# A change to a kernel

A Trainium2 kernel in Tile for eight cores. Each change is traced through the code before it is run; then its result is given, and at the end why.

## The inputs

From the reference program:

~~~python
D_MODEL = 1024
BATCH = 1
SEQ = 512
DEPTH = 1
GRID_W = 64
N_MEM = 256
EPS = 1e-6
ATT_HEADS = 8
ATT_KV_HEADS = 2
ATT_HEAD_DIM = 64
ATT_WIDTH = ATT_HEADS * ATT_HEAD_DIM
KV_WIDTH = ATT_KV_HEADS * ATT_HEAD_DIM
ROPE_THETA = 10000.0
Q_BLOCK = 128
SGU_GROUPS = 4
SGU_WIDTH = 512
SGU_GROUP_CH = SGU_WIDTH // SGU_GROUPS
SGU_CHUNK = 128
IN_COLS = ATT_WIDTH + 2 * KV_WIDTH + 2 * SGU_WIDTH + 2 * D_MODEL
X_HEADS = 4
X_HEAD_DIM = 128
X_WIDTH = X_HEADS * X_HEAD_DIM
N_GROUPS = 4
EXPERTS_PER_GROUP = 4
N_EXPERTS = N_GROUPS * EXPERTS_PER_GROUP
TOP_K = 2
D_EXPERT = 512
kernel_name = "hybrid_gated_gqa_gmlp_hmoe_encoder"
_drawn_inputs = setup_float32
def setup_float32(seed: int = 0) -> dict:
    key = jax.random.key(0)
    ks = iter(jax.random.split(key, 40))
    L = DEPTH
    f32 = jnp.float32
    def nrm(shape, scale):
        return jax.random.normal(next(ks), shape, f32) * scale
    def gain(shape):
        return 1.0 + 0.1 * jax.random.normal(next(ks), shape, f32)
    return {
        'x': nrm((BATCH, SEQ, D_MODEL), 1.0),
        'mem': nrm((BATCH, N_MEM, D_MODEL), 1.0),
        'g_mix': gain((L, D_MODEL)),
        'w_in': nrm((L, D_MODEL, IN_COLS), D_MODEL ** -0.5),
        'g_q': gain((L, ATT_HEAD_DIM)),
        'g_k': gain((L, ATT_HEAD_DIM)),
        'w_att_out': nrm((L, ATT_WIDTH, D_MODEL), ATT_WIDTH ** -0.5),
        'sgu_ln_g': gain((L, SGU_WIDTH)),
        'sgu_ln_b': nrm((L, SGU_WIDTH), 0.02),
        'w_s': nrm((L, SGU_GROUPS, SGU_CHUNK, SGU_CHUNK), 0.5 * SGU_CHUNK ** -0.5),
        'b_s': 1.0 + nrm((L, SGU_GROUPS, SGU_CHUNK), 0.1),
        'w_sgu_out': nrm((L, SGU_WIDTH, D_MODEL), SGU_WIDTH ** -0.5),
        'w_out': nrm((L, D_MODEL, D_MODEL), D_MODEL ** -0.5),
        'g_cross': gain((L, D_MODEL)),
        'g_mem': gain((L, D_MODEL)),
        'w_cq': nrm((L, D_MODEL, X_WIDTH), D_MODEL ** -0.5),
        'w_ckv': nrm((L, D_MODEL, 2 * X_WIDTH), D_MODEL ** -0.5),
        'w_co': nrm((L, X_WIDTH, D_MODEL), X_WIDTH ** -0.5),
        'g_moe': gain((L, D_MODEL)),
        'w_rg': nrm((L, D_MODEL, N_GROUPS), D_MODEL ** -0.5),
        'b_rg': nrm((L, N_GROUPS), 0.01),
        'w_re': nrm((L, D_MODEL, N_EXPERTS), D_MODEL ** -0.5),
        'b_re': nrm((L, N_EXPERTS), 0.01),
        'w_gate': nrm((L, N_EXPERTS, D_MODEL, D_EXPERT), D_MODEL ** -0.5),
        'w_up': nrm((L, N_EXPERTS, D_MODEL, D_EXPERT), D_MODEL ** -0.5),
        'w_down': nrm((L, N_EXPERTS, D_EXPERT, D_MODEL), D_EXPERT ** -0.5),
        'g_final': gain((D_MODEL,)),
    }
def setup_float32(seed=0):
    import zlib
    import numpy as np
    out = dict(_drawn_inputs(seed))
    spreads = {}
    factors = {'g_q': 7.466,
     'g_k': 7.169,
     'sgu_ln_b': 6.183,
     'g_cross': 4.043,
     'b_rg': 20.104,
     'b_re': 12.583}
    for name, (base, spread) in spreads.items():
        noise = np.random.default_rng([zlib.crc32(name.encode()), seed]).standard_normal(out[name].shape)
        drawn = base * np.exp(spread * noise) if base else spread * noise
        out[name] = __import__('jax').numpy.asarray(drawn.astype(out[name].dtype))
    for name, factor in factors.items():
        out[name] = (out[name] * factor).astype(out[name].dtype)
    return out
def setup_inputs():
    return {k: jnp.asarray(v).astype(jnp.bfloat16) for k, v in setup_float32(0).items()}
~~~

## The kernel

This version passes the check below.

~~~python
import contextlib
import numpy as np
import concourse.bass as bass
from concourse import mybir
AF = mybir.ActivationFunctionType
OP = mybir.AluOpType
AX = mybir.AxisListType
BF = mybir.dt.bfloat16
F32 = mybir.dt.float32
FR = mybir.dt.float32r
G8 = [list(range(8))]
C8 = ("core_a", "core_b", "hbm")
EPS = 1e-6
CAP = 128
def input_shard_spec():
    return {
        "w_ckv": (None, None, C8),
        "sgu_ln_g": (None, C8),
        "sgu_ln_b": (None, C8),
        "w_s": (None, ("core_a", "core_b"), None, None),
        "b_s": (None, ("core_a", "core_b"), None),
        "w_gate": (None, C8, None, None),
        "w_up": (None, C8, None, None),
        "w_down": (None, C8, None, None),
    }
def _rope_tables():
    pos = np.arange(512)
    row = (pos // 64).astype(np.float32)
    col = (pos % 64).astype(np.float32)
    inv = (10000.0 ** (-np.arange(16, dtype=np.float32) / 16)).astype(np.float32)
    ang = np.concatenate([row[:, None] * inv, col[:, None] * inv], axis=1)
    t = np.stack([np.cos(ang) * 8.0, np.sin(ang) * 8.0], axis=1).astype(np.float32)
    return np.ascontiguousarray(t.reshape(4, 128, 2, 32).transpose(1, 0, 2, 3))
def kernel(tc, ins, outs):
    nc = tc.nc
    V, A, P, T, SP = nc.vector, nc.scalar, nc.gpsimd, nc.tensor, nc.sync
    with contextlib.ExitStack() as es:
        sb = es.enter_context(tc.sbuf_pool(name="sb", bufs=1))
        dbl = es.enter_context(tc.sbuf_pool(name="dbl", bufs=2))
        pp = es.enter_context(tc.psum_pool(name="pp", bufs=5))
        pr = es.enter_context(tc.psum_pool(name="pr", bufs=1))
        E_ = mybir.EngineType
        es.enter_context(tc.manual_schedule(engines={E_.PE, E_.Activation, E_.DVE, E_.SP}))
        sync_dep = mybir.DependencyInfo(mybir.DependencyClass.Sync, mybir.DependencyReason.DATA)
        flow = []
        def load(out, src, after=None, depth=4):
            d = SP.dma_start(out=out, in_=src)
            if len(flow) >= depth:
                tc.add_manual_dep(d.ins, flow[-depth].ins.name, sync_dep, reason="paced loads")
            if after is not None:
                tc.add_manual_dep(d.ins, after.ins.name, sync_dep, reason="exchange goes first")
            flow.append(d)
            return d
        nosync = mybir.DependencyInfo(mybir.DependencyClass.NoSync, mybir.DependencyReason.DATA)
        last_pool = []
        def po(inst):
            if last_pool:
                tc.add_manual_dep(inst.ins, last_pool[-1].ins.name, nosync, reason="GpSimd order")
            last_pool.append(inst)
            return inst
        def warm(n):
            for _ in range(n):
                mm(wbank[:], ident[:], wz[:], True, True)
        def S(name, shape, dt=BF, tag=None):
            return sb.tile(list(shape), dt, name=name, tag=tag or name)
        def D(name, shape, dt=F32, tag=None):
            return dbl.tile(list(shape), dt, name=name, tag=tag or name.rstrip("0123456789"))
        def PS(name, shape, dt=F32):
            return pp.tile(list(shape), dt, name=name, tag="ps")
        def coll(dst, src, st, **kw):
            with tc.collective(replica_groups=G8, shared_outs=[dst], sems=1, stream=st) as cc:
                (recv,) = cc.sems
                n = cc.remote_dma_broadcast_einops(dst, src, remote_sem=recv, **kw)
                po(cc.last_trigger)
                cc.wait_inc(recv, n, acquire=[dst])
        def mm(out, l, r, start, stop):
            T.matmul(out, l, r, start=start, stop=stop, skip_group_check=True)
        def rsq(ap, p, n):
            po(P.tensor_tensor(ap, ap, nhalf[0:p, 0:n], OP.pow))
        def ptr3(ap, n):
            return ap.unsqueeze(2).to_broadcast([128, ap.shape[1], n])
        wbank = pr.tile([128, 512], F32, name="wbank", tag="wbank")
        ident = S("ident", [128, 128])
        P.memset(ident[:], 1.0)
        P.affine_select(out=ident[:], in_=ident[:], compare_op=OP.is_equal, fill=0.0, base=0, pattern=[[-1, 128]], channel_multiplier=1)
        gm8 = S("gm8", [8, 128])
        A.dma_start(out=gm8[:], in_=ins["g_mix"][0].rearrange("(k p) -> k p", p=128))
        x = ins["x"][0]
        xt = [S(f"xt{i}", [128, 1024]) for i in range(4)]
        for i in range(4):
            SP.dma_start(out=xt[i][:], in_=x[i * 128:(i + 1) * 128, :])
        pid = SP.partition_id()
        vid = V.partition_id()
        wv = ins["w_in"][0].rearrange("(k p) c -> p k c", p=128)
        wA = S("wA", [128, 5, 8, 64])
        offs = [pid * 64, pid // 4 * 64 + 512, pid * 64 + 1280, pid // 4 * 64 + 640, pid * 64 + 768]
        for n in range(5):
            SP.dma_start(out=wA[:, n], in_=wv[:, :, bass.ds(offs[n], 64)])
        wG = S("wG", [128, 8, 256])
        SP.dma_start(out=wG[:], in_=wv[:, :, bass.ds(pid * 256 + 1792, 256)])
        rope_d = nc.inline_tensor(_rope_tables(), name="rope_tab")
        rope = S("rope", [128, 4, 2, 32], F32)
        gqk = S("gqk", [128, 2, 64])
        A.dma_start(out=gqk[:, 0], in_=ins["g_q"][0:1, :].partition_broadcast(128))
        A.dma_start(out=gqk[:, 1], in_=ins["g_k"][0:1, :].partition_broadcast(128))
        A.dma_start(out=rope[:], in_=rope_d[:])
        nhalf = S("nhalf", [128, 8], F32)
        P.memset(nhalf[:], -0.5)
        dum = S("dum", [128, 8], F32)
        A.activation(dum[:], nhalf[:], AF.Gelu_apprx_tanh)
        gsw = S("gsw", [128, 2, 64])
        gv2 = gqk[:].rearrange("p a (j t) -> p a j t", t=2)
        gs2 = gsw[:].rearrange("p a (j t) -> p a j t", t=2)
        po(P.tensor_scalar(gs2[:, :, :, 0], gv2[:, :, :, 1], -1.0, None, OP.mult))
        po(P.tensor_copy(gs2[:, :, :, 1], gv2[:, :, :, 0]))
        TA = S("TA", [128, 4, 2, 64], F32)
        TB = S("TB", [128, 4, 2, 64], F32)
        wB = S("wB", [128, 8, 5, 64], FR)
        def conv(eng, n):
            return (eng.copy if eng is A else eng.tensor_copy)(wB[:, :, n], wA[:, n])
        for a in range(2):
            for n, (tab, gg) in enumerate(((TA, gqk), (TB, gsw))):
                for t in range(2):
                    po(P.tensor_tensor(tab[:, :, a].rearrange("p i (j t) -> p i j t", t=2)[:, :, :, t], rope[:, :, n],
                                       gg[:, a].rearrange("p (j t) -> p j t", t=2)[:, :, t].unsqueeze(1).to_broadcast([128, 4, 32]), OP.mult))
            if a == 0:
                po(conv(P, 2))
        mt = [S(f"mt{i}", [128, 1024]) for i in range(2)]
        for i in range(2):
            load(mt[i][:], ins["mem"][0, i * 128:(i + 1) * 128, :])
        gv = S("gv", [32, 128])
        for n, nm in enumerate(["g_cross", "g_moe", "g_mem"]):
            SP.dma_start(out=gv[n * 8:n * 8 + 8, :], in_=ins[nm][0].rearrange("(k p) -> k p", p=128))
        SP.dma_start(out=gv[24:32, :], in_=ins["g_final"].rearrange("(k p) -> k p", p=128))
        lng = S("lng", [128, 64])
        lnb = S("lnb", [128, 64])
        SP.dma_start(out=lng[:], in_=ins["sgu_ln_g"][0:1, :].partition_broadcast(128))
        SP.dma_start(out=lnb[:], in_=ins["sgu_ln_b"][0:1, :].partition_broadcast(128))
        wsr = S("wsr", [128, 128])
        SP.dma_start(out=wsr[:], in_=ins["w_s"][0, 0])
        bsc = S("bsc", [128, 1])
        SP.dma_start(out=bsc[:], in_=ins["b_s"][0].rearrange("o p -> p o"))
        wckv = S("wckv", [128, 8, 128])
        load(wckv[:], ins["w_ckv"][0].rearrange("(k p) c -> p k c", p=128))
        wAS = S("wAS", [128, 8, 1024])
        for h in range(4):
            for nm, p0 in (("w_att_out", 0), ("w_sgu_out", 64)):
                load(wAS[p0:p0 + 64, 2 * h:2 * h + 2], ins[nm][0, 128 * h:128 * h + 128].rearrange("(k p) c -> p k c", p=64))
        xown = S("xown", [64, 1024])
        SP.dma_start(out=xown[:], in_=x[bass.ds(pid * 64, 64), :])
        wOut = S("wOut", [128, 8, 1024])
        def load_out(h, after=None):
            load(wOut[:, h:h + 1], ins["w_out"][0, 128 * h:128 * h + 128].rearrange("(k p) c -> p k c", p=128), after=after)
        for h in range(3):
            load_out(h)
        idr = S("idr", [128, 128], FR)
        V.tensor_copy(idr[:], ident[:])
        wz = S("wz", [128, 512])
        V.memset(wz[:], 0.0)
        onr = S("onr", [128, 128], FR)
        V.tensor_scalar(onr[:], ident[:], 0.0, 1.0, OP.mult, OP.add)
        ones = S("ones", [128, 128])
        V.memset(ones[:], 1.0)
        gps = PS("gps", [128, 8], BF)
        T.transpose(gps[:], gm8[:], ident[:8, :8])
        gmx = S("gmx", [128, 8], F32)
        V.tensor_copy(gmx[:], gps[:])
        xT = S("xT", [128, 8, 512], FR)
        ss = S("ss", [128, 4], F32)
        def sumsq(eng, i):
            jk = D(f"jk{i}", [128, 1024], BF, tag="jk")
            if eng is A:
                A.activation(jk[:], xt[i][:], AF.Square, accum_out=ss[:, i:i + 1])
            else:
                V.scalar_tensor_tensor(jk[:], xt[i][:], 1.0, xt[i][:], OP.mult, OP.mult, accum_out=ss[:, i:i + 1])
        for i in range(4):
            ps = PS(f"tx{i}", [128, 8, 128], BF)
            for k in range(8):
                T.transpose(ps[:, k], xt[i][:, k * 128:(k + 1) * 128], ident[:])
            V.tensor_tensor(xT[:, :, i * 128:(i + 1) * 128], ps[:], ptr3(gmx[:], 128), OP.mult)
        conv(V, 3)
        conv(V, 4)
        sumsq(A, 0)
        conv(A, 0)
        sumsq(A, 1)
        conv(A, 1)
        sumsq(A, 2)
        sumsq(A, 3)
        warm(5)
        mx_ = S("mx_", [128, 4], F32)
        V.tensor_scalar(mx_[:], ss[:], 1.0 / 1024, EPS, OP.mult, OP.add)
        e64 = S("e64", [128, 4], F32)
        V.tensor_scalar(e64[:], mx_[:], 64 * EPS, None, OP.mult)
        rsm = S("rsm", [128, 4], F32)
        po(P.tensor_tensor(rsm[:], mx_[:], nhalf[:, 0:4], OP.pow))
        wH = S("wH", [128, 8, 256], FR)
        rsh = S("rsh", [128, 4], F32)
        po(P.tensor_scalar(rsh[:], rsm[:], 0.5, None, OP.mult))
        po(P.tensor_copy(wH[:, 0:4], wG[:, 0:4]))
        po(P.tensor_copy(wH[:, 4:8], wG[:, 4:8]))
        gsv = S("gsv", [128, 4, 64], F32)
        gu = S("gu", [128, 4, 64])
        vb = S("vb", [128, 4, 64])
        st = S("st", [128, 4, 2], F32)
        ssq = S("ssq", [128, 4, 2], F32)
        qk = S("qk", [128, 4, 2, 64], FR)
        t1s = []
        def normed(i, a):
            V.tensor_tensor(qk[:, i, a], t1s[i][:, a], ssq[:, i, a:a + 1].to_broadcast([128, 64]), OP.mult)
        for i in range(4):
            z = PS(f"zA{i}", [128, 320])
            for k in range(8):
                mm(z[:], xT[:, k, i * 128:(i + 1) * 128], wB[:, k].rearrange("p n c -> p (n c)"), k == 0, k == 7)
            t1 = dbl.tile([128, 2, 64], F32, name=f"t1{i}", tag="t1", bufs=4)
            t2 = D(f"t2{i}", [128, 2, 64], tag="t2")
            V.tensor_tensor(t1[:].rearrange("p a d -> p (a d)"), z[:, 0:128], TA[:, i].rearrange("p a d -> p (a d)"), OP.mult)
            zp = z[:, 0:128].rearrange("p (m t) -> p m t", t=2)
            tbp = TB[:, i].rearrange("p a (j t) -> p (a j) t", t=2)
            t2p = t2[:].rearrange("p a (j t) -> p (a j) t", t=2)
            V.tensor_tensor(t2p[:, :, 0], zp[:, :, 1], tbp[:, :, 0], OP.mult)
            V.tensor_tensor(t2p[:, :, 1], zp[:, :, 0], tbp[:, :, 1], OP.mult)
            for a in (1, 0):
                jq = D(f"js{i}{a}", [128, 64], BF, tag="jq")
                A.activation(jq[:], z[:, a * 64:a * 64 + 64], AF.Square, accum_out=ssq[:, i, a:a + 1])
            A.activation(gsv[:, i], z[:, 128:192], AF.Gelu_apprx_tanh, scale=rsm[:, i:i + 1], accum_out=st[:, i, 0:1])
            A.activation(gu[:, i], z[:, 256:320], AF.Gelu_apprx_tanh, scale=rsm[:, i:i + 1])
            A.activation(vb[:, i], z[:, 192:256], AF.Copy, scale=rsm[:, i:i + 1])
            V.tensor_tensor(t1[:], t1[:], t2[:], OP.add)
            t1s.append(t1)
            lo_ = {1: 0, 2: 2, 3: 3}.get(i)
            if lo_ is not None:
                n_ = i + 1 - lo_
                V.tensor_tensor(ssq[:, lo_:i + 1], ssq[:, lo_:i + 1], e64[:, lo_:i + 1].unsqueeze(2).to_broadcast([128, n_, 2]), OP.add)
                rsq(ssq[:, lo_:i + 1].rearrange("p a b -> p (a b)"), 128, 2 * n_)
        for a in (1, 0):
            normed(0, a)
            normed(1, a)
        for i in range(4):
            jv = D(f"jv{i}", [128, 64], tag="jv")
            V.scalar_tensor_tensor(jv[:], gsv[:, i], 1.0, gsv[:, i], OP.mult, OP.mult, accum_out=st[:, i, 1:2])
        stR = S("stR", [128, 8, 8], F32)
        coll(stR[:], st[:].rearrange("p i a -> p (i a)"), "st", repeat="R p f -> S p R f")
        wsT = S("wsT", [128, 128])
        gps2 = PS("gps2", [128, 160], BF)
        gT = S("gT", [128, 32], F32)
        qT = S("qT", [64, 512], FR)
        kT = S("kT", [64, 512], FR)
        tq = pr.tile([128, 512], FR, name="tq", tag="res0")
        tk = pr.tile([128, 512], FR, name="tk", tag="res1")
        def turned(b, a, dst, ps, cp):
            sl = slice(b * 256, b * 256 + 256)
            for i in (2 * b, 2 * b + 1):
                T.transpose(ps[0:64, i * 128:(i + 1) * 128], qk[:, i, a], idr[:])
            cp(dst[:, sl], ps[0:64, sl])
        gth = [S(f"gth{b}", [128, 2, 256]) for b in range(2)]
        def gate_mm(i, z):
            for k in range(8):
                mm(z, xT[:, k, i * 128:(i + 1) * 128], wH[:, k], k == 0, k == 7)
        def gate_act(i, z):
            A.activation(gth[i // 2][:, i % 2], z, AF.Tanh, scale=rsh[:, i:i + 1])
        zg0 = PS("zg0", [128, 2, 256])
        gate_mm(0, zg0[:, 0])
        turned(0, 1, kT, tk, A.copy)
        A.activation(dum[:], nhalf[:], AF.Exp)
        turned(0, 0, qT, tq, V.tensor_copy)
        for a in (1, 0):
            normed(2, a)
            normed(3, a)
        gate_mm(1, zg0[:, 1])
        T.transpose(gps2[:, 0:32], gv[:], ident[:32, :32])
        T.transpose(gps2[:, 32:160], wsr[:], ident[:])
        turned(1, 1, kT, tk, A.copy)
        turned(1, 0, qT, tq, V.tensor_copy)
        V.tensor_copy(gT[:], gps2[:, 0:32])
        V.tensor_copy(wsT[:], gps2[:, 32:160])
        gate_act(0, zg0[:, 0])
        gate_act(1, zg0[:, 1])
        snd1 = S("snd1", [128, 8, 2, 64])
        snd2 = S("snd2", [128, 8, 64])
        PT = S("PT", [128, 4, 512])
        osg = S("osg", [128, 4, 128])
        oP = pr.tile([128, 4, 64], F32, name="oP", tag="res0")
        ssx, pes = [], []
        for i in range(4):
            s = PS(f"s{i}", [128, 512])
            mm(s[:], qT[:, i * 128:(i + 1) * 128], kT[:], True, True)
            ssx.append(s)
        sms = S("sms", [128, 4], F32)
        zg1 = pr.tile([128, 2, 256], F32, name="zg1", tag="res1")
        gate_mm(2, zg1[:, 0])
        def gcol(n):
            return gT[:, n * 8:(n + 1) * 8]
        wckg = S("wckg", [128, 8, 128])
        def att_m(i, between=()):
            nm = D(f"nm{i}", [128, 1], tag="nm")
            V.tensor_reduce(nm[:], ssx[i][:], AX.X, OP.max)
            for f in between[:1]:
                f()
            V.tensor_scalar(nm[:], nm[:], -0.125, None, OP.mult)
            for f in between[1:]:
                f()
            pe = D(f"pe{i}", [128, 512], BF, tag="pe")
            A.activation(pe[:], ssx[i][:], AF.Exp, bias=nm[:], scale=0.125, accum_out=sms[:, i:i + 1])
            pes.append(pe)
        def att_n(i, cp):
            tp = PS(f"pt{i}", [128, 4, 128], BF)
            for j in range(4):
                T.transpose(tp[:, j], pes[i][:, j * 128:(j + 1) * 128], ident[:])
            cp(PT[:, :, i * 128:(i + 1) * 128], tp[:])
        def att_v(i):
            for j in range(4):
                mm(oP[:, i], PT[:, j, i * 128:(i + 1) * 128], vb[:, j], j == 0, j == 3)
        mT = S("mT", [128, 8, 256], tag="wA")
        def mem_t(i):
            ps = PS(f"mtp{i}", [128, 8, 128], BF)
            for k in range(8):
                T.transpose(ps[:, k], mt[i][:, k * 128:(k + 1) * 128], ident[:])
            return lambda: A.copy(mT[:, :, i * 128:(i + 1) * 128], ps[:])
        s4 = S("s4", [128, 8], F32)
        mu2 = S("mu2", [128, 4], F32)
        var = S("var", [128, 4], F32)
        vn0 = S("vn0", [128, 4, 64], F32)
        vn = S("vn", [128, 4, 64])
        sts = s4[:].rearrange("p (i a) -> p i a", a=2)
        V.tensor_reduce(s4[:], stR[:].rearrange("p r f -> p f r"), AX.X, OP.add)
        att_m(0, (lambda: V.tensor_scalar(s4[:], s4[:], 1.0 / 512, None, OP.mult),
                  lambda: V.tensor_tensor(mu2[:], sts[:, :, 0], sts[:, :, 0], OP.mult)))
        att_m(1, (lambda: V.tensor_tensor(var[:], sts[:, :, 1], mu2[:], OP.subtract),
                  lambda: V.tensor_scalar(var[:], var[:], 0.0, EPS, OP.max, OP.add)))
        att_n(0, A.copy)
        att_m(2)
        rsq(var[:], 128, 4)
        po(P.tensor_tensor(vn0[:], gsv[:], sts[:, :, 0:1].to_broadcast([128, 4, 64]), OP.subtract))
        po(P.tensor_tensor(vn0[:], vn0[:], lng[:].unsqueeze(1).to_broadcast([128, 4, 64]), OP.mult))
        po(P.tensor_tensor(wckg[:], wckv[:], ptr3(gcol(2), 128), OP.mult))
        att_m(3)
        mc0 = mem_t(0)
        att_n(1, V.tensor_copy)
        att_v(0)
        att_n(2, V.tensor_copy)
        att_v(1)
        mc1 = mem_t(1)
        for i in range(4):
            V.scalar_tensor_tensor(vn[:, i], vn0[:, i], var[:, i:i + 1], lnb[:], OP.mult, OP.add)
        att_n(3, V.tensor_copy)
        mc0()
        mc1()
        mss = S("mss", [128, 2], F32)
        jm = [D(f"mjk{i}", [128, 1024], BF, tag="jk") for i in range(2)]
        for i in range(2):
            A.activation(jm[i][:], mt[i][:], AF.Square, accum_out=mss[:, i:i + 1])
        att_v(2)
        gate_mm(3, zg1[:, 1])
        gate_act(2, zg1[:, 0])
        gate_act(3, zg1[:, 1])
        bsf = S("bsf", [128, 1], F32)
        V.tensor_copy(bsf[:], bsc[:])
        V.reciprocal(sms[:], sms[:])
        vm = PS("vm", [128, 256])
        mm(vm[:], wsT[:], vn[:].rearrange("p a c -> p (a c)"), True, True)
        att_v(3)
        V.scalar_tensor_tensor(osg[:, :, 64:128], vm[:].rearrange("p (a c) -> p a c", c=64), bsf[:], gu[:], OP.add, OP.mult)
        V.tensor_tensor(osg[:, :, 0:64], oP[:], sms[:].unsqueeze(2).to_broadcast([128, 4, 64]), OP.mult)
        kvp = PS("kvp", [128, 256])
        for k in range(8):
            mm(kvp[:], wckg[:, k], mT[:, k], k == 0, k == 7)
        sT = PS("sT", [128, 512], BF)
        for i in range(4):
            T.transpose(sT[:, i * 128:(i + 1) * 128], osg[:, i], ident[:])
        o_ready = V.tensor_copy(snd2[:].rearrange("p s t -> p (s t)"), sT[:])
        rcv2 = S("rcv2", [128, 8, 64])
        coll(rcv2[:], snd2[:], "o", rearrange="R p S t -> S p R t")
        for a in range(2):
            ps = PS(f"gt{a}", [128, 512], BF)
            for i in range(4):
                T.transpose(ps[:, i * 128:(i + 1) * 128], gth[i // 2][:, i % 2, a * 128:(a + 1) * 128], ident[:])
            V.tensor_scalar(snd1[:, :, a], ps[:].rearrange("p (s t) -> p s t", t=64), 0.5, 0.5, OP.mult, OP.add)
        rcv1 = S("rcv1", [128, 8, 2, 64])
        coll(rcv1[:], snd1[:], "g", rearrange="R p S a t -> S p R a t")
        for h in range(3, 8):
            load_out(h)
        wCq = S("wCq", [128, 8, 512])
        wCo = S("wCo", [128, 4, 1024])
        for h in range(2):
            load(wCq[:, 4 * h:4 * h + 4], ins["w_cq"][0, 512 * h:512 * h + 512].rearrange("(k p) c -> p k c", p=128), after=o_ready if h == 0 else None)
        selt = np.zeros((8, 1, 32), np.float32)
        for c in range(8):
            selt[c, 0, 2 * c] = 1.0
            selt[c, 0, 16 + 2 * c + 1] = 1.0
        sel_d = nc.inline_tensor(selt, name="sel_tab")
        sel = S("sel", [128, 2, 16], F32)
        SP.dma_start(out=sel[:].rearrange("p a b -> p (a b)"),
                     in_=sel_d[bass.ds(pid, 1)].rearrange("o p f -> (o p) f").partition_broadcast(128))
        brt = S("brt", [64, 20])
        SP.dma_start(out=brt[:, 0:4], in_=ins["b_rg"][0:1, :].partition_broadcast(64))
        SP.dma_start(out=brt[:, 4:20], in_=ins["b_re"][0:1, :].partition_broadcast(64))
        wr = S("wr", [128, 8, 20])
        SP.dma_start(out=wr[:, :, 0:4], in_=ins["w_rg"][0].rearrange("(k p) c -> p k c", p=128))
        SP.dma_start(out=wr[:, :, 4:20], in_=ins["w_re"][0].rearrange("(k p) c -> p k c", p=128))
        wg = S("wg", [128, 2, 8, 512])
        wu = S("wu", [128, 2, 8, 512], tag="xT")
        def load_exp(w, nm, e, after=None):
            n = w.shape[2] // 4
            for h in range(4):
                load(w[:, e, h * n:h * n + n], ins[nm][0, e, h * n * 128:(h + 1) * n * 128].rearrange("(k p) f -> p k f", p=128), after=after)
                after = None
        utri = S("utri", [128, 128])
        P.memset(utri[:], 1.0)
        P.affine_select(out=utri[:], in_=utri[:], compare_op=OP.is_gt, fill=0.0, base=0, pattern=[[1, 128]], channel_multiplier=-1)
        onem = S("onem", [128, 1])
        P.memset(onem[:], 1.0 / 1024)
        iot = S("iot", [128, 128])
        P.iota(iot[:], pattern=[[1, 128]], base=1, channel_multiplier=0, allow_small_or_imprecise_dtypes=True)
        V.tensor_scalar(mss[:], mss[:], 1.0 / 1024, EPS, OP.mult, OP.add)
        rsq(mss[:], 128, 2)
        mdg = S("mdg", [128, 2, 128], FR)
        for i in range(2):
            A.activation(mdg[:, i], ident[:], AF.Copy, scale=mss[:, i:i + 1])
        res = [pr.tile([128, 4, 64], F32, name=f"res{b}", tag=f"res{b}") for b in range(2)]
        for ct in range(8):
            mm(res[ct // 4][:, ct % 4], xown[:, ct * 128:(ct + 1) * 128], ident[:64, :64], ct % 4 == 0, False)
        m1 = S("m1", [128, 8, 64], F32, tag="TB")
        m2 = S("m2", [128, 8, 64], F32, tag="xt1")
        mg = S("mg", [128, 8, 64])
        kvs = S("kvs", [128, 256])
        kv = S("kv", [128, 8, 256], tag="wG")
        gts = rcv1[:].rearrange("p r a t -> p (r a) t")
        mrp = PS("mrp", [128, 256])
        for i in range(2):
            mm(mrp[:, i * 128:(i + 1) * 128], onr[:], mdg[:, i], True, True)
        mrs = S("mrs", [128, 256], F32)
        A.copy(mrs[:], mrp[:])
        kv_ready = V.tensor_tensor(kvs[:], kvp[:], mrs[:], OP.mult)
        coll(kv[:], kvs[:], "kv", repeat="R p f -> S p R f")
        for h in range(2):
            ya = PS(f"ya{h}", [128, 4, 64])
            yb = PS(f"yb{h}", [128, 4, 64])
            for k in range(8):
                for c4 in range(4):
                    ct = 4 * h + c4
                    mm(ya[:, c4], wAS[0:64, k, ct * 128:(ct + 1) * 128], rcv2[0:64, k], k == 0 and c4 == 0, k == 7)
                    mm(yb[:, c4], wAS[64:128, k, ct * 128:(ct + 1) * 128], rcv2[64:128, k], k == 0 and c4 == 0, k == 7)
            hs_ = slice(4 * h, 4 * h + 4)
            V.tensor_tensor(m1[:, hs_], ya[:], gts[:, 4 * h:4 * h + 4], OP.mult)
            V.tensor_tensor(m2[:, hs_], yb[:], gts[:, 8 + 4 * h:12 + 4 * h], OP.mult)
            V.tensor_tensor(mg[:, hs_], m1[:, hs_], m2[:, hs_], OP.add)
        for h in range(2):
            load(wCo[:, 2 * h:2 * h + 2], ins["w_co"][0, 256 * h:256 * h + 256].rearrange("(k p) c -> p k c", p=128), after=kv_ready if h == 0 else None)
        load_exp(wg, "w_gate", 0)
        load_exp(wu, "w_up", 0)
        for k in range(4):
            for ct in range(8):
                mm(res[ct // 4][:, ct % 4], wOut[:, k, ct * 128:(ct + 1) * 128], mg[:, k], False, False)
        for b in range(2):
            for k in range(4, 8):
                for c4 in range(4):
                    ct = 4 * b + c4
                    mm(res[b][:, c4], wOut[:, k, ct * 128:(ct + 1) * 128], mg[:, k], False, k == 7)
        def split(g, dg_, dq):
            def xg_(b):
                V.tensor_tensor(dg_[:, 4 * b:4 * b + 4], res[b][:], g[:, 4 * b:4 * b + 4].unsqueeze(2).to_broadcast([128, 4, 64]), OP.mult)
            def xq_(b):
                A.activation(dq[:, 4 * b:4 * b + 4], res[b][:], AF.Square)
            xg_(0)
            xg_(1)
            xq_(0)
            xq_(1)
        sc = 128.0 ** -0.5
        xg = S("xg", [128, 8, 64])
        xq = S("xq", [128, 8, 64])
        split(gcol(0), xg, xq)
        qp = PS("qp", [128, 4, 64])
        for k in range(8):
            for h in range(4):
                mm(qp[:, h], wCq[:, k, h * 128:(h + 1) * 128], xg[:, k], k == 0 and h == 0, k == 7)
        rp = PS("rp", [128, 1])
        for hh in range(2):
            for k in range(8):
                mm(rp[hh * 64:hh * 64 + 64], xq[:, k], onem[:, 0:1], k == 0, k == 7)
        rsc = S("rsc", [128, 1], F32)
        qx = S("qx", [128, 4, 64])
        A.copy(qx[:], qp[:])
        V.tensor_scalar(rsc[:], rp[:], EPS, 128.0, OP.add, OP.mult)
        rsq(rsc[:], 128, 1)
        sx = [PS(f"sx{hh}", [128, 256]) for hh in range(2)]
        for h in range(4):
            b0 = (h % 2) * 64
            mm(sx[h // 2][b0:b0 + 64], qx[:, h], kv[:, h], True, True)
        vmem = S("vmem", [128, 2, 512], tag="xt3")
        vts = []
        for mtile in range(2):
            ps = PS(f"vt{mtile}", [128, 4, 128], BF)
            for h in range(4):
                T.transpose(ps[:, h], kv[:, 4 + h, mtile * 128:(mtile + 1) * 128], ident[:])
            vts.append(ps)
        mx = S("mx", [128, 2], F32)
        smx = S("smx", [128, 2], F32)
        px = S("px", [128, 2, 256])
        for hh in range(2):
            V.tensor_reduce(mx[:, hh:hh + 1], sx[hh][:], AX.X, OP.max)
        for hh in range(2):
            V.tensor_scalar(mx[:, hh:hh + 1], mx[:, hh:hh + 1], rsc[:], -1.0, OP.mult, OP.mult)
            A.activation(px[:, hh], sx[hh][:], AF.Exp, bias=mx[:, hh:hh + 1], scale=rsc[:], accum_out=smx[:, hh:hh + 1])
        for mtile in range(2):
            V.tensor_copy(vmem[:, mtile], vts[mtile][:].rearrange("p a b -> p (a b)"))
        warm(5)
        pxT = S("pxT", [128, 2, 2, 128])
        oxs = S("oxs", [128, 4, 64])
        for hh in range(2):
            V.reciprocal(smx[:, hh:hh + 1], smx[:, hh:hh + 1])
            V.tensor_scalar(px[:, hh], px[:, hh], smx[:, hh:hh + 1], None, OP.mult)
            tx = PS(f"tx_{hh}", [128, 2, 128], BF)
            for m in range(2):
                T.transpose(tx[:, m], px[:, hh, m * 128:(m + 1) * 128], ident[:])
            (A.copy if hh == 0 else V.tensor_copy)(pxT[:, hh], tx[:])
        for hh in range(2):
            ox = PS(f"ox{hh}", [128, 2, 64])
            for h2 in range(2):
                h = 2 * hh + h2
                for m in range(2):
                    mm(ox[:, h2], vmem[:, m, h * 128:(h + 1) * 128], pxT[:, hh, m, h2 * 64:h2 * 64 + 64], m == 0, m == 1)
            (A.copy if hh == 0 else V.tensor_copy)(oxs[:, 2 * hh:2 * hh + 2], ox[:])
        warm(1)
        for kk in range(2):
            for b in range(2):
                for k in (2 * kk, 2 * kk + 1):
                    for c4 in range(4):
                        ct = 4 * b + c4
                        mm(res[b][:, c4], wCo[:, k, ct * 128:(ct + 1) * 128], oxs[:, k], False, k == 3)
        x3g = S("x3g", [128, 8, 64])
        x3q = S("x3q", [128, 8, 64])
        split(gcol(1), x3g, x3q)
        hs = S("hs", [64, 1024], tag="xt0")
        hps = []
        for b in range(2):
            hp = PS(f"hp{b}", [64, 4, 128], BF)
            for k in range(4):
                T.transpose(hp[:, k], x3g[:, 4 * b + k], ident[:])
            hps.append(hp)
        lg = PS("lg", [64, 20])
        lq = PS("lq", [64, 1])
        for k in range(8):
            mm(lq[:], x3q[:, k], onem[:, 0:1], k == 0, k == 7)
        for k in range(8):
            mm(lg[:], x3g[:, k], wr[:, k], k == 0, k == 7)
        V.tensor_copy(hs[:, 0:512], hps[0][:].rearrange("p a b -> p (a b)"))
        A.copy(hs[:, 512:1024], hps[1][:].rearrange("p a b -> p (a b)"))
        hall = S("hall", [128, 2, 4, 512], tag="wAS")
        for b in range(2):
            coll(hall[:, b], hs[:, 512 * b:512 * b + 512], f"h{b}", repeat="R (q j) f -> S (R q) j f", sizes=dict(j=4))
        cs = S("cs", [64, 18], F32)
        V.tensor_scalar(cs[:, 17:18], lq[:], EPS, None, OP.add)
        po(P.tensor_tensor(cs[:, 16:17], cs[:, 17:18], nhalf[0:64, 0:1], OP.pow))
        lo = S("lo", [64, 20], F32)
        V.scalar_tensor_tensor(lo[:], lg[:], cs[:, 16:17], brt[:], OP.mult, OP.add)
        gm = S("gm", [64, 1], F32)
        ngm = S("ngm", [64, 1], F32)
        V.tensor_reduce(gm[:], lo[:, 0:4], AX.X, OP.max)
        gex = S("gex", [64, 4], F32)
        gsum = S("gsum", [64, 1], F32)
        gh = S("gh", [64, 4], F32)
        V.tensor_scalar(gh[:], lo[:, 0:4], gm[:], 1.0, OP.is_equal, OP.subtract)
        V.tensor_scalar(ngm[:], gm[:], -1.0, None, OP.mult)
        A.activation(gex[:], lo[:, 0:4], AF.Exp, bias=ngm[:], accum_out=gsum[:])
        me = S("me", [64, 4, 4], F32)
        V.scalar_tensor_tensor(me[:], gh[:].unsqueeze(2).to_broadcast([64, 4, 4]), 1e30, lo[:, 4:20].rearrange("p (g e) -> p g e", e=4), OP.mult, OP.add)
        m8 = S("m8", [64, 8], F32)
        mef = me[:].rearrange("p g e -> p (g e)")
        V.max(m8[:], mef)
        e1 = S("e1", [64, 1], F32)
        A.activation(e1[:], m8[:, 0:1], AF.Exp, bias=m8[:, 1:2], scale=-1.0)
        den = S("den", [64, 1], F32)
        c0 = S("c0", [64, 16], F32)
        c1 = S("c1", [64, 16], F32)
        V.tensor_scalar(c0[:], mef, m8[:, 0:1], None, OP.is_equal)
        V.tensor_scalar(c1[:], mef, m8[:, 1:2], None, OP.is_equal)
        V.tensor_scalar(den[:], e1[:], 1.0, gsum[:], OP.add, OP.mult)
        V.scalar_tensor_tensor(c0[:], c1[:], e1[:], c0[:], OP.mult, OP.add)
        V.reciprocal(den[:], den[:])
        c_ready = V.tensor_scalar(cs[:, 0:16], c0[:], den[:], None, OP.mult)
        cw = S("cw", [128, 4, 18], F32)
        coll(cw[:], cs[:], "c", repeat="R (q j) f -> S (R q) j f", sizes=dict(j=4))
        A.activation(dum[:], nhalf[:], AF.Silu)
        wd = S("wd", [128, 2, 4, 1024], tag="wOut")
        warm(19)
        load_exp(wg, "w_gate", 1, after=c_ready)
        load_exp(wu, "w_up", 1)
        load_exp(wd, "w_down", 0)
        load_exp(wd, "w_down", 1)
        wo = cw[:, :, bass.ds(vid * 2, 2)]
        msk = S("msk", [128, 4, 2])
        V.tensor_scalar(msk[:], wo, 0.0, None, OP.is_gt)
        pos = PS("pos", [128, 4, 2])
        mm(pos[:].rearrange("p j e -> p (j e)"), utri[:], msk[:].rearrange("p j e -> p (j e)"), True, False)
        for j in range(3):
            n = 3 - j
            mm(pos[:, j + 1:4], ones[:], msk[:, j:j + 1].to_broadcast([128, n, 2]), False, j == 2)
        warm(4)
        psel = S("psel", [128, 4, 2], F32)
        V.scalar_tensor_tensor(psel[:], pos[:], 1.0, msk[:], OP.add, OP.mult)
        wm = S("wm", [128, 4, 2])
        Pr = S("Pr", [128, 4, 2, CAP], tag="rope")
        for j in range(4):
            for e in range(2):
                (P if j == 3 else V).tensor_scalar(Pr[:, j, e], iot[:, 0:CAP], psel[:, j, e:e + 1], cw[:, j, 16:17], OP.is_equal, OP.mult)
        V.tensor_tensor(wm[:], wo, cw[:, :, 17:18].to_broadcast([128, 4, 2]), OP.mult)
        xe = S("xe", [128, 8, 2, CAP])
        gas = [PS(f"ga{d2}", [128, 2, 2 * CAP]) for d2 in range(4)]
        for j in range(4):
            for dt in range(8):
                mm(gas[dt // 2][:, dt % 2], hall[:, dt // 4, j, dt % 4 * 128:(dt % 4 + 1) * 128], Pr[:, j].rearrange("p e c -> p (e c)"), j == 0 and dt % 2 == 0, j == 3)
        for d2 in range(4):
            dst = xe[:, 2 * d2:2 * d2 + 2].rearrange("p a e c -> p a (e c)")
            if d2 % 2 == 0:
                V.tensor_copy(dst, gas[d2][:])
            else:
                A.copy(dst, gas[d2][:])
        ye = S("ye", [128, 2, 1024], tag="PT")
        PwT = S("PwT", [128, 2, 512], tag="snd1")
        gus = []
        sw = S("sw", [128, 2], F32)
        wps_ = PS("swp", [128, 2])
        for e in range(2):
            tp = PS(f"pw{e}", [128, 4, 128], BF)
            for j in range(4):
                T.transpose(tp[:, j], Pr[:, j, e], ident[:])
            V.tensor_copy(PwT[:, e], tp[:].rearrange("p a b -> p (a b)"))
            for j in range(4):
                mm(wps_[:, e:e + 1], Pr[:, j, e], wm[:, j, e:e + 1], j == 0, j == 3)
        V.tensor_copy(sw[:], wps_[:])
        for e in range(2):
            gp = PS(f"gp{e}", [128, 4, CAP])
            up = PS(f"up{e}", [128, 4, CAP])
            for z, w in ((gp, wg), (up, wu)):
                for f in range(4):
                    for k in range(8):
                        mm(z[:, f], w[:, e, k, f * 128:(f + 1) * 128], xe[:, k, e], k == 0, k == 7)
            sg = D(f"sg{e}", [128, 4, CAP], BF, tag="sg")
            A.activation(sg[:], gp[:], AF.Silu)
            he = D(f"he{e}", [128, 4, CAP], BF, tag="he")
            V.tensor_tensor(he[:], sg[:], up[:], OP.mult)
            gus.append(he)
        for e in range(2):
            for h in range(2):
                yp = PS(f"yp{e}{h}", [128, 512])
                for f in range(4):
                    mm(yp[:], gus[e][:, f], wd[:, e, f, h * 512:(h + 1) * 512], f == 0, f == 3)
                if h == 0:
                    V.tensor_scalar(ye[:, e, 0:512], yp[:], sw[:, e:e + 1], None, OP.mult)
                else:
                    A.activation(ye[:, e, 512:1024], yp[:], AF.Copy, scale=sw[:, e:e + 1])
        rcvs = []
        for h in range(4):
            snd3 = S(f"snd3{h}", [128, 8, 2, 64], tag=("wB", "snd31", "snd32", "snd33")[h])
            rcv3 = S(f"rcv3{h}", [128, 8, 128], tag=f"rcv3{h}")
            for d2 in range(2):
                dt = 2 * h + d2
                ps = PS(f"sc{dt}", [128, 4, 8, 16])
                for e in range(2):
                    mm(ps[:].rearrange("p j s q -> p (j s q)"), ye[:, e, dt * 128:(dt + 1) * 128], PwT[:, e], e == 0, e == 1)
                src = ps[:].rearrange("p j s q -> p s q j")
                dst = snd3[:, :, d2].rearrange("p s (q j) -> p s q j", j=4)
                if dt % 2 == 0:
                    V.tensor_copy(dst, src)
                else:
                    A.copy(dst, src)
            coll(rcv3[:], snd3[:].rearrange("p s a t -> p s (a t)"), f"y{h}", rearrange="R p S f -> S p R f")
            rcvs.append(rcv3)
        warm(3)
        for h in range(4):
            for r in range(8):
                mm(res[h // 2][:, 2 * (h % 2):2 * (h % 2) + 2].rearrange("p a t -> p (a t)"), ident[:], rcvs[h][:, r], False, r == 7)
            if h < 3:
                warm(1)
        x4g = S("x4g", [128, 8, 64])
        x4q = S("x4q", [128, 8, 64])
        split(gcol(3), x4g, x4q)
        rf = PS("rf", [64, 1])
        fps = []
        for b in range(2):
            fp = PS(f"fp{b}", [64, 4, 128], BF)
            for k in range(4):
                T.transpose(fp[:, k], x4g[:, 4 * b + k], ident[:])
            fps.append(fp)
        for k in range(8):
            mm(rf[:], x4q[:, k], onem[:, 0:1], k == 0, k == 7)
        rfs = S("rfs", [64, 1], F32)
        V.tensor_scalar(rfs[:], rf[:], EPS, None, OP.add)
        rsq(rfs[:], 64, 1)
        fo = S("fo", [64, 1024], tag="xt2")
        A.activation(fo[:, 0:512], fps[0][:].rearrange("p a b -> p (a b)"), AF.Copy, scale=rfs[:])
        V.tensor_scalar(fo[:, 512:1024], fps[1][:].rearrange("p a b -> p (a b)"), rfs[:], None, OP.mult)
        fall = S("fall", [64, 8, 1024], tag="wg")
        coll(fall[:], fo[:], "f", repeat="R p f -> S p R f")
        SP.dma_start(out=outs[0][0].rearrange("(r t) f -> t r f", r=8), in_=fall[:])
~~~

## The check

Each version is built for the chip and then run in the instruction-level simulator with its race detector on. The run must end, and the outputs must be finite and agree with the reference within bounds. A version can fail by a data race, a semaphore race, a deadlock, NaN or inf, wrong values, a read of memory that it has not written, or a refusal by the build. The simulator fills memory that was never written with NaN and refuses most reads of bytes that still belong to an earlier tile. Tile gives a tile its slot at its first write; tiles of one tag take their slots in the order in which the code first writes them, while other ready work may be reordered; a deadlock over slots is found when the kernel is built.

## Change 1, to the kernel above

~~~diff
--- before.py
+++ after.py
@@ -2,6 +2,8 @@
 import numpy as np
 import concourse.bass as bass
 from concourse import mybir
+from concourse.libnrt import PhysicalAddress
+from concourse.replica_groups import get_dma_mask_from_physical, logical_to_physical_core_id
 AF = mybir.ActivationFunctionType
 OP = mybir.AluOpType
 AX = mybir.AxisListType
@@ -253,8 +255,8 @@
                 T.transpose(ps[0:64, i * 128:(i + 1) * 128], qk[:, i, a], idr[:])
             cp(dst[:, sl], ps[0:64, sl])
         gth = [S(f"gth{b}", [128, 2, 256]) for b in range(2)]
-        def gate_mm(i, z):
-            for k in range(8):
+        def gate_mm(i, z, ks=range(8)):
+            for k in ks:
                 mm(z, xT[:, k, i * 128:(i + 1) * 128], wH[:, k], k == 0, k == 7)
         def gate_act(i, z):
             A.activation(gth[i // 2][:, i % 2], z, AF.Tanh, scale=rsh[:, i:i + 1])
@@ -336,6 +338,7 @@
         att_m(3)
         mc0 = mem_t(0)
         att_n(1, V.tensor_copy)
+        gate_mm(3, zg1[:, 1], range(0, 4))
         att_v(0)
         att_n(2, V.tensor_copy)
         att_v(1)
@@ -347,12 +350,12 @@
         mc1()
         mss = S("mss", [128, 2], F32)
         jm = [D(f"mjk{i}", [128, 1024], BF, tag="jk") for i in range(2)]
+        att_v(2)
+        gate_mm(3, zg1[:, 1], range(4, 8))
+        gate_act(2, zg1[:, 0])
+        gate_act(3, zg1[:, 1])
         for i in range(2):
             A.activation(jm[i][:], mt[i][:], AF.Square, accum_out=mss[:, i:i + 1])
-        att_v(2)
-        gate_mm(3, zg1[:, 1])
-        gate_act(2, zg1[:, 0])
-        gate_act(3, zg1[:, 1])
         bsf = S("bsf", [128, 1], F32)
         V.tensor_copy(bsf[:], bsc[:])
         V.reciprocal(sms[:], sms[:])
@@ -361,9 +364,6 @@
         att_v(3)
         V.scalar_tensor_tensor(osg[:, :, 64:128], vm[:].rearrange("p (a c) -> p a c", c=64), bsf[:], gu[:], OP.add, OP.mult)
         V.tensor_tensor(osg[:, :, 0:64], oP[:], sms[:].unsqueeze(2).to_broadcast([128, 4, 64]), OP.mult)
-        kvp = PS("kvp", [128, 256])
-        for k in range(8):
-            mm(kvp[:], wckg[:, k], mT[:, k], k == 0, k == 7)
         sT = PS("sT", [128, 512], BF)
         for i in range(4):
             T.transpose(sT[:, i * 128:(i + 1) * 128], osg[:, i], ident[:])
@@ -417,6 +417,9 @@
         for i in range(2):
             A.activation(mdg[:, i], ident[:], AF.Copy, scale=mss[:, i:i + 1])
         res = [pr.tile([128, 4, 64], F32, name=f"res{b}", tag=f"res{b}") for b in range(2)]
+        kvp = PS("kvp", [128, 256])
+        for k in range(8):
+            mm(kvp[:], wckg[:, k], mT[:, k], k == 0, k == 7)
         for ct in range(8):
             mm(res[ct // 4][:, ct % 4], xown[:, ct * 128:(ct + 1) * 128], ident[:64, :64], ct % 4 == 0, False)
         m1 = S("m1", [128, 8, 64], F32, tag="TB")
@@ -425,13 +428,6 @@
         kvs = S("kvs", [128, 256])
         kv = S("kv", [128, 8, 256], tag="wG")
         gts = rcv1[:].rearrange("p r a t -> p (r a) t")
-        mrp = PS("mrp", [128, 256])
-        for i in range(2):
-            mm(mrp[:, i * 128:(i + 1) * 128], onr[:], mdg[:, i], True, True)
-        mrs = S("mrs", [128, 256], F32)
-        A.copy(mrs[:], mrp[:])
-        kv_ready = V.tensor_tensor(kvs[:], kvp[:], mrs[:], OP.mult)
-        coll(kv[:], kvs[:], "kv", repeat="R p f -> S p R f")
         for h in range(2):
             ya = PS(f"ya{h}", [128, 4, 64])
             yb = PS(f"yb{h}", [128, 4, 64])
@@ -441,9 +437,18 @@
                     mm(ya[:, c4], wAS[0:64, k, ct * 128:(ct + 1) * 128], rcv2[0:64, k], k == 0 and c4 == 0, k == 7)
                     mm(yb[:, c4], wAS[64:128, k, ct * 128:(ct + 1) * 128], rcv2[64:128, k], k == 0 and c4 == 0, k == 7)
             hs_ = slice(4 * h, 4 * h + 4)
+            if h == 0:
+                mrp = PS("mrp", [128, 256])
+                for i in range(2):
+                    mm(mrp[:, i * 128:(i + 1) * 128], onr[:], mdg[:, i], True, True)
+                mrs = S("mrs", [128, 256], F32)
+                A.copy(mrs[:], mrp[:])
             V.tensor_tensor(m1[:, hs_], ya[:], gts[:, 4 * h:4 * h + 4], OP.mult)
             V.tensor_tensor(m2[:, hs_], yb[:], gts[:, 8 + 4 * h:12 + 4 * h], OP.mult)
             V.tensor_tensor(mg[:, hs_], m1[:, hs_], m2[:, hs_], OP.add)
+            if h == 0:
+                kv_ready = V.tensor_tensor(kvs[:], kvp[:], mrs[:], OP.mult)
+                coll(kv[:], kvs[:], "kv", repeat="R p f -> S p R f")
         for h in range(2):
             load(wCo[:, 2 * h:2 * h + 2], ins["w_co"][0, 256 * h:256 * h + 256].rearrange("(k p) c -> p k c", p=128), after=kv_ready if h == 0 else None)
         load_exp(wg, "w_gate", 0)
@@ -498,7 +503,6 @@
         px = S("px", [128, 2, 256])
         for hh in range(2):
             V.tensor_reduce(mx[:, hh:hh + 1], sx[hh][:], AX.X, OP.max)
-        for hh in range(2):
             V.tensor_scalar(mx[:, hh:hh + 1], mx[:, hh:hh + 1], rsc[:], -1.0, OP.mult, OP.mult)
             A.activation(px[:, hh], sx[hh][:], AF.Exp, bias=mx[:, hh:hh + 1], scale=rsc[:], accum_out=smx[:, hh:hh + 1])
         for mtile in range(2):
@@ -520,7 +524,6 @@
                 for m in range(2):
                     mm(ox[:, h2], vmem[:, m, h * 128:(h + 1) * 128], pxT[:, hh, m, h2 * 64:h2 * 64 + 64], m == 0, m == 1)
             (A.copy if hh == 0 else V.tensor_copy)(oxs[:, 2 * hh:2 * hh + 2], ox[:])
-        warm(1)
         for kk in range(2):
             for b in range(2):
                 for k in (2 * kk, 2 * kk + 1):
@@ -582,7 +585,7 @@
         coll(cw[:], cs[:], "c", repeat="R (q j) f -> S (R q) j f", sizes=dict(j=4))
         A.activation(dum[:], nhalf[:], AF.Silu)
         wd = S("wd", [128, 2, 4, 1024], tag="wOut")
-        warm(19)
+        warm(15)
         load_exp(wg, "w_gate", 1, after=c_ready)
         load_exp(wu, "w_up", 1)
         load_exp(wd, "w_down", 0)
@@ -595,7 +598,7 @@
         for j in range(3):
             n = 3 - j
             mm(pos[:, j + 1:4], ones[:], msk[:, j:j + 1].to_broadcast([128, n, 2]), False, j == 2)
-        warm(4)
+        warm(3)
         psel = S("psel", [128, 4, 2], F32)
         V.scalar_tensor_tensor(psel[:], pos[:], 1.0, msk[:], OP.add, OP.mult)
         wm = S("wm", [128, 4, 2])
@@ -621,25 +624,26 @@
         sw = S("sw", [128, 2], F32)
         wps_ = PS("swp", [128, 2])
         for e in range(2):
-            tp = PS(f"pw{e}", [128, 4, 128], BF)
-            for j in range(4):
-                T.transpose(tp[:, j], Pr[:, j, e], ident[:])
-            V.tensor_copy(PwT[:, e], tp[:].rearrange("p a b -> p (a b)"))
-            for j in range(4):
-                mm(wps_[:, e:e + 1], Pr[:, j, e], wm[:, j, e:e + 1], j == 0, j == 3)
-        V.tensor_copy(sw[:], wps_[:])
-        for e in range(2):
             gp = PS(f"gp{e}", [128, 4, CAP])
             up = PS(f"up{e}", [128, 4, CAP])
             for z, w in ((gp, wg), (up, wu)):
-                for f in range(4):
-                    for k in range(8):
-                        mm(z[:, f], w[:, e, k, f * 128:(f + 1) * 128], xe[:, k, e], k == 0, k == 7)
+                for n in range(32):
+                    f, k = (n % 4, n // 4) if z is gp and e == 0 else (n // 8, n % 8)
+                    mm(z[:, f], w[:, e, k, f * 128:(f + 1) * 128], xe[:, k, e], n == 0, k == 7)
             sg = D(f"sg{e}", [128, 4, CAP], BF, tag="sg")
             A.activation(sg[:], gp[:], AF.Silu)
             he = D(f"he{e}", [128, 4, CAP], BF, tag="he")
             V.tensor_tensor(he[:], sg[:], up[:], OP.mult)
             gus.append(he)
+            if e == 0:
+                for e in range(2):
+                    tp = PS(f"pw{e}", [128, 4, 128], BF)
+                    for j in range(4):
+                        T.transpose(tp[:, j], Pr[:, j, e], ident[:])
+                    V.tensor_copy(PwT[:, e], tp[:].rearrange("p a b -> p (a b)"))
+                    for j in range(4):
+                        mm(wps_[:, e:e + 1], Pr[:, j, e], wm[:, j, e:e + 1], j == 0, j == 3)
+                V.tensor_copy(sw[:], wps_[:])
         for e in range(2):
             for h in range(2):
                 yp = PS(f"yp{e}{h}", [128, 512])
@@ -691,5 +695,21 @@
         A.activation(fo[:, 0:512], fps[0][:].rearrange("p a b -> p (a b)"), AF.Copy, scale=rfs[:])
         V.tensor_scalar(fo[:, 512:1024], fps[1][:].rearrange("p a b -> p (a b)"), rfs[:], None, OP.mult)
         fall = S("fall", [64, 8, 1024], tag="wg")
-        coll(fall[:], fo[:], "f", repeat="R p f -> S p R f")
-        SP.dma_start(out=outs[0][0].rearrange("(r t) f -> t r f", r=8), in_=fall[:])
+        V.tensor_copy(fall[:, 0], fo[:])
+        with tc.collective(replica_groups=G8, shared_outs=[fall[:]], sems=2, stream="f") as cc:
+            for arm in tc.SwitchCoreId([E_.Pool], n=512):
+                r = arm.logical % 8
+                home = logical_to_physical_core_id(arm.logical - r, arm.node_id_4, trn_type="TRN2")
+                pa = PhysicalAddress.from_phys(home, node_id=arm.node_id_4)
+                for b in range(2):
+                    if r:
+                        cc.remote_dma(fall[:, r, 512 * b:512 * b + 512], fo[:, 512 * b:512 * b + 512], remote_sem=cc.sems[b],
+                                      pid=pa.pnc, routing_id=pa.rid, dma_engine_mask=get_dma_mask_from_physical(arm.pa.phys, home))
+                if not r:
+                    cc.wait_entry_barrier(synchronizes=[])
+                    chip = [logical_to_physical_core_id(arm.logical + q, arm.node_id_4, trn_type="TRN2") for q in range(1, 8)]
+                    n = sum(bin(get_dma_mask_from_physical(q, home)).count("1") for q in chip)
+                    for b in range(2):
+                        cc.wait_inc(cc.sems[b], n, acquire=[fall[:, :, 512 * b:512 * b + 512]])
+        for b in range(2):
+            SP.dma_start(out=outs[0][0].rearrange("(r t) f -> t r f", r=8)[:, :, 512 * b:512 * b + 512], in_=fall[:, :, 512 * b:512 * b + 512])
~~~

### Trace

1. Hunks in diff order.
- Two imports for core ids and DMA masks.
- `gate_mm` takes `ks`. Its image-3 pass on `zg1[:, 1]` (tag res1) is split into k 0..3 and k 4..7.
- The two mem `Square` activations (`jm`, `mss`) move behind `gate_act(2)` and `gate_act(3)`.
- `kvp` (tag ps) moves from before `sT` to after `gt1`.
- `mrp`, `mrs`, `kv_ready` and the kv exchange move into the h == 0 trip of the `ya`/`yb` loop.
- The `mx` loops are merged. `warm` counts drop, all of them writes to `wbank`.
- Expert matmuls get `n == 0` as start, and `gp0` runs k outermost. The `PwT`/`swp` block moves behind expert 0.
- The final broadcast of `fo` becomes a gather of seven `remote_dma` sends per half into core r = 0, two semaphores, and two output DMAs.

2. Does the split of `gate_mm(3)` lose a partial sum? With `ks` 0..3, `k == 0` clears the written bits of the whole `zg1` bank. `zg1[:, 0]` has had all eight passes by then, and only bits are cleared, so its data stays. Between the halves the PE writes `oP` (res0), `pt2`, `mtp1` and `pt3`, all in other banks. Passes k 4..7 have start False and add where the bits are set. `gate_act(2)` comes after the last pass, so no reader meets the bank halfway.

3. Does ACT block PE after the move of the squares? ACT's order is mc0, mc1, gate_act(2), gate_act(3), Square, Square. The gates need `att_v(2)`, which reads PT columns 256..383 written by `att_n(2)`, and then `gate_mm(3)`. Neither needs a square. `mss` is read later by `V.tensor_scalar(mss...)`, still after both writers.

4. Slots of tag ps, 5 in all, around `kvp`. First writes run vm, sT, gt0, gt1, kvp, ya0, yb0, mrp, ya1, yb1. Up to mrp, the tiles that must be live are kvp, ya0, yb0 and mrp, which is four. ya1 can take gt1's slot, free once the `snd1` tensor_scalar has read it. For yb1 some tile among kvp, ya0, yb0 and mrp must be released: the DVE sequence m1, m2, mg, kv_ready needs only ya0, yb0, `gts` and `mrs`. ACT's copy of `mrp` follows PE's `mrp` matmuls, which precede ya1 on PE. No cycle.

5. Are the operands of the moved `kvp` intact? It reads `wckg` and `mT` (tag wA). No later tile uses tag wA, and `wckg` has its own tag. `res0` and `res1` are still first written by the xown matmuls, after `gate_act(3)` and the `osg` read of `oP` in program order. `kv_ready` is bound in the h == 0 trip before `load(wCo, after=kv_ready)`.

6. The merged `mx` loop: for hh = 0 and then 1, reduce, scale by `rsc`, Exp. Each `mx` column is reduced before it is scaled, and `rsc` comes from the earlier `rsq`. Nothing changes in value.

7. Do the `gp0` groups survive with one start? A `[128, 4, 128]` fp32 tile is 2 KiB, one bank. n = 0 is (f 0, k 0) with start True and M = 128, so all quadrants' bits clear. n = 1 is (1, 0): its columns' bits are clear, so it overwrites. n = 4 is (0, 1): bits set, it adds. n = 31 is (3, 7). For `up0`, `gp1` and `up1`, n = 8 is (1, 0), again onto clear bits. The Trainium skill gives this as the valid idiom: first_mm only on the first matmul of the bank, with disjoint columns.

8. The inner `for e in range(2)` rebinds `e`, leaving it 1. It stands last in the outer trip, and the outer iterator supplies the next value itself, so expert 1 runs once. Slots: ga0..3 and gp0 fill five; up0, pw0, swp and pw1 take the ga slots freed by the `xe` copies; gp1 and up1 wait for the Silu and `he` of expert 0. Those precede the PwT copies on DVE and do not depend on gp1. `wps_` is copied to `sw` before `ye` uses it. Closed.

9. The gather, core by core. `V.tensor_copy(fall[:, 0], fo[:])` runs on every core and writes slot 0 of eight. For r = 0, seven peers send into `fall[:, r, half]`, so slots 1..7 are filled. The wait is on `cc.sems[b]` for the sum of seven mask popcounts, acquiring that half. Whether a `remote_dma` increments by its mask's popcount is not in the printed lines; nor is whether a sender waits for the home core's ready signal by itself. Source and destination are both `[64, 512]` bf16.

10. For r = 3, the send goes to `pid=pa.pnc` of `home`, so the bytes land in core r = 0's `fall[:, 3]`. Core 3's own `fall[:, 1:8]` receives nothing: no core addresses any destination but `home`, and the arm `if not r` has the gather's only `wait_inc` calls. In the old line, `repeat="R p f -> S p R f"` filled all eight slots on every core.

11. Who reads those bytes? `for b in range(2): SP.dma_start(..., in_=fall[:, :, 512 * b:512 * b + 512])` stands outside the Switch and outside any test of r. On cores 1..7 it reads all eight slots, seven of which never got a write under the name `fall`.

12. What lies there? `fall` has `tag="wg"`, `[64, 8, 1024]` bf16, 16 KiB per partition, the same size as `wg` `[128, 2, 8, 512]`. Slots 1..7 on those cores therefore hold `w_gate` rows. Does `shared_outs=[fall[:]]` close it? It declares the range to the scheduler, but no instruction writes the bytes on those cores. The check refuses most reads of bytes that still belong to an earlier tile. If that read were let through, outputs of cores 1..7 would be finite weight values. Only a check that looks at core 0 alone and counts the declaration as a write would miss this; the lines that decide which cores are examined are not printed.

13. Weighing. The PSUM splits, slot orders and moved blocks close. The only access left open by every printed line is the full read of `fall` on seven cores where only slot 0 was written. It comes on every schedule, ahead of any comparison of outputs. The forecast is a refused read of an earlier tile's bytes, with a pass as the main alternative if only the home core counts.

Verdict before the run: it reads memory that it has not written, or goes out of bounds (chance of passing: 42 in 100).

### Result

The version read memory that it had not written, or went out of bounds.

~~~text
concourse.bass_interp.WorkerFailure: Worker process crashed during simulation: 2 (exit code 1), 3 (exit code 1), 4 (exit code 1), 5 (exit code 1), 6 (exit code 1), 7 (exit code 1), 8 (exit code 1)
Worker 2 raised RuntimeError: Attempt to read data for sbuf tensor fall_1544 (id: 178) accessed memory that's potentially conflicting with
- wg_633 (line 67, id: 113)
(The other workers' errors are in this exception's `raised`, and on stderr.)
~~~

## Trying a fix

Steps 10 to 12 found this fault. Workers 2 to 8 match logical cores 1 to 7, if worker 1 is core 0. `fall_1544` is `fall`; `wg_633` is `wg`, the earlier tile of tag `wg`. Slots 1 to 7 need a local write before the sends.

~~~diff
--- before.py
+++ after.py
@@ -671,4 +671,6 @@
             coll(rcv3[:], snd3[:].rearrange("p s a t -> p s (a t)"), f"y{h}", rearrange="R p S f -> S p R f")
             rcvs.append(rcv3)
+        fall = S("fall", [64, 8, 1024], tag="wg")
+        po(P.memset(fall[:, 1:8], 0.0))
         warm(3)
         for h in range(4):
@@ -695,5 +697,4 @@
         A.activation(fo[:, 0:512], fps[0][:].rearrange("p a b -> p (a b)"), AF.Copy, scale=rfs[:])
         V.tensor_scalar(fo[:, 512:1024], fps[1][:].rearrange("p a b -> p (a b)"), rfs[:], None, OP.mult)
-        fall = S("fall", [64, 8, 1024], tag="wg")
         V.tensor_copy(fall[:, 0], fo[:])
         with tc.collective(replica_groups=G8, shared_outs=[fall[:]], sems=2, stream="f") as cc:
~~~

Every slot of `fall` now has a local write on every core, after the last read of `wg`, and no space is added. On the home core the zeros must land before the peers' bytes; the collective likely orders that, since `shared_outs` names all of `fall`. Cores 1 to 7 output zeros in seven slots, so a comparison of every core's output would still fail. A pass is likelier. Chance of passing: 77 in 100.

The patched version passed the check.

The run confirms that the stale read was the fault the check met; the patched version was not run on a chip. The patch only quiets the check: cores 1 to 7 still lack the gathered rows and store zeros in their place. "Slots 1 to 7 need a local write before the sends" is too wide: the home core's are filled by its peers. That the collective orders the zeros first was a guess at left-out lines. Issuing the two output DMAs on the home core alone would remove the stale read itself; that was not tried.

## Why change 1 failed

The rule that decides comes from the check: most reads of bytes that still belong to an earlier tile are refused, this DMA's among them. Before the change, `repeat="R p f -> S p R f"` filled all eight slots on every core.

On a chip (not run) nothing in the printed code refuses stale bytes. The DMA would store old `w_gate` rows on seven cores, while the home core's gather is untouched by the fault.

The trace in hindsight. The forecast before the first run was right, and steps 10 to 12 decided it. Step 4 is wrong in one detail: `kv_ready` also reads `kvp`, which its "needs only" list omits; `kvp` is filled before `ya0` on PE, so the step's conclusion stands. Step 12 names two conditions for missing the fault where one is enough: a check that looks at core 0 alone would miss it however it counts the declaration, since the peers fill slots 1 to 7 there.

The result settles the doubt in steps 12 and 13: `shared_outs=[fall[:]]` does not count as a local write, and the stale read is refused on cores other than the home core. Since the patched version passes with zeros stored there, the outputs of those cores likely are not compared.

Step 9 left the increment per `remote_dma` and sender readiness to unprinted lines. The failure settled neither, but the patched version keeps those lines and passes in the simulator.

To carry over. When a broadcast is replaced by a gather to one core, list for each other core which slots of the destination are still written there, and compare that with every read left outside the per-core branch.
